# A change to a kernel

A Trainium2 kernel in Tile for eight cores. Each change is traced through the code before it is run; then its result is given, and at the end why.

## The inputs

From the reference program:

~~~python
D_MODEL = 1024
BATCH = 1
SEQ = 256
DEPTH = 1
DEC_BATCH = 1
DEC_SEQ = 1024
PAST_LEN = 128
HEAD_DIM = 64
A_HEADS = 8
A_KV_HEADS = 2
A_WINDOW = 128
B_GROUPS = ((128, 1), (512, 4), (2048, 16))
B_HEADS_PER_GROUP = 4
B_HEADS = B_HEADS_PER_GROUP * len(B_GROUPS)
N_BIAS_HEADS = A_HEADS + B_HEADS
REL_BUCKETS = 32
REL_MAX_DISTANCE = 1024
D_FF = 4 * D_MODEL
A_Q = A_HEADS * HEAD_DIM
A_KV = A_KV_HEADS * HEAD_DIM
B_W = B_HEADS * HEAD_DIM
B_OUT = B_HEADS_PER_GROUP * HEAD_DIM
IN_COLS = A_Q + 2 * A_KV + 3 * B_W + 2 * D_MODEL
RMS_EPS = 1e-6
NEG_INF = -1e30
kernel_name = 'hybrid_gated_window_dilated_encoder'
_drawn_inputs = setup_float32
def setup_float32(seed: int = 0) -> dict:
    key = jax.random.key(0)
    ks = jax.random.split(key, 14)
    def nrm(k, shape, scale):
        return scale * jax.random.normal(k, shape, jnp.float32)
    return {
        'x_prompt': nrm(ks[0], (BATCH, SEQ, D_MODEL), 1.0),
        'x_sample': nrm(ks[1], (DEC_BATCH, DEC_SEQ, D_MODEL), 1.0),
        'rel_bias': nrm(ks[2], (REL_BUCKETS, N_BIAS_HEADS), 0.5),
        'g_mix': 1.0 + nrm(ks[3], (DEPTH, D_MODEL), 0.05),
        'w_in': nrm(ks[4], (DEPTH, D_MODEL, IN_COLS), D_MODEL ** -0.5),
        'b_gate': nrm(ks[5], (DEPTH, 2 * D_MODEL), 0.1),
        'w_branch_a': nrm(ks[6], (DEPTH, A_Q, D_MODEL), A_Q ** -0.5),
        'w_branch_b': nrm(ks[7], (DEPTH, B_OUT, D_MODEL), B_OUT ** -0.5),
        'w_out': nrm(ks[8], (DEPTH, D_MODEL, D_MODEL), D_MODEL ** -0.5),
        'attn_sink': nrm(ks[9], (DEPTH, A_HEADS), 0.5),
        'g_mlp': 1.0 + nrm(ks[10], (DEPTH, D_MODEL), 0.05),
        'w_up': nrm(ks[11], (DEPTH, D_MODEL, D_FF), D_MODEL ** -0.5),
        'w_down': nrm(ks[12], (DEPTH, D_FF, D_MODEL), D_FF ** -0.5),
        'g_final': 1.0 + nrm(ks[13], (D_MODEL,), 0.05),
    }
def setup_float32(seed=0):
    import zlib
    import numpy as np
    out = dict(_drawn_inputs(seed))
    spreads = {}
    factors = {'g_mix': 6.058, 'b_gate': 8.0, 'attn_sink': 8.0, 'g_mlp': 4.64}
    for name, (base, spread) in spreads.items():
        noise = np.random.default_rng([zlib.crc32(name.encode()), seed]).standard_normal(out[name].shape)
        drawn = base * np.exp(spread * noise) if base else spread * noise
        out[name] = __import__('jax').numpy.asarray(drawn.astype(out[name].dtype))
    for name, factor in factors.items():
        out[name] = (out[name] * factor).astype(out[name].dtype)
    return out
def setup_inputs():
    return {k: jnp.asarray(v).astype(jnp.bfloat16) for k, v in setup_float32(0).items()}
~~~

## The kernel

This version passes the check below.

~~~python
import numpy as np
import ml_dtypes
from concourse import mybir
import concourse.bass as bass
from concourse.masks import make_identity
BF = mybir.dt.bfloat16
F16 = mybir.dt.float16
F32 = mybir.dt.float32
ACT = mybir.ActivationFunctionType
ALU = mybir.AluOpType
GROUPS = [list(range(8))]
D = 1024
W = 512
C = 256
NEG = -8.0e30
EPS = 1e-6
def input_shard_spec():
    return {}
def _bucket(rel):
    half, max_exact = 16, 8
    n = np.abs(rel)
    large = max_exact + (np.log(np.maximum(n, 1) / max_exact) / np.log(1024 / max_exact) * (half - max_exact)).astype(np.int32)
    large = np.minimum(large, half - 1)
    return (np.where(rel > 0, half, 0) + np.where(n < max_exact, n, large)).astype(np.int32)
def _lines():
    d = np.arange(W) - C
    out = np.zeros((33, 9, W), np.float32)
    def put(i, steps, valid, scale):
        b = _bucket(steps * scale)
        for x in range(W):
            if valid[x]:
                out[b[x], i, x] = 8.0
            else:
                out[32, i, x] = NEG
    put(0, 2 * d - 1, np.abs(2 * d - 1) <= 64, 1)
    put(1, 2 * d, np.abs(2 * d) <= 64, 1)
    put(2, 2 * d + 1, np.abs(2 * d + 1) <= 64, 1)
    put(3, d, np.abs(d) <= 128, 1)
    put(4, 2 * d, np.abs(2 * d) <= 64, 4)
    put(5, 2 * d + 1, np.abs(2 * d + 1) <= 64, 4)
    put(6, d // 2, (d % 2 == 0) & (np.abs(d // 2) <= 64), 16)
    put(7, d // 2, (d % 2 == 0) & (np.abs(d // 2) <= 64), 4)
    put(8, d // 8, (d % 8 == 0) & (np.abs(d // 8) <= 64), 16)
    return out.reshape(33, 9 * W).astype(ml_dtypes.bfloat16)
LINE_COL = [1, 1, 0, 2, 2, 3, 2, 3]
def kernel(tc, ins, outs):
    nc = tc.nc
    xs_d, xp_d = ins["x_sample"][0], ins["x_prompt"][0]
    w_in, w_a, w_b, w_o = ins["w_in"][0], ins["w_branch_a"][0], ins["w_branch_b"][0], ins["w_out"][0]
    w_up, w_dn = ins["w_up"][0], ins["w_down"][0]
    onehot_d = nc.inline_tensor(_lines(), name="bias_onehot")
    blk = (np.arange(128)[:, None] % 32 == np.arange(128)[None, :] % 32).astype(np.float32)
    blk_d = nc.inline_tensor(blk, name="blk_ones")
    lines_d = nc.dram_tensor("bias_lines", [8, W], BF)
    pid = nc.sync.partition_id()
    pa = nc.scalar.partition_id()
    as_, aj_ = pa % 2, pa // 2
    pg = nc.gpsimd.partition_id()
    from contextlib import ExitStack
    with ExitStack() as st, nc.allow_non_contiguous_dma(reason="small vectors"):
        cst = st.enter_context(tc.sbuf_pool(name="cst", bufs=1))
        wk = st.enter_context(tc.sbuf_pool(name="wk", bufs=1))
        rg = st.enter_context(tc.sbuf_pool(name="rg", bufs=1))
        ps = st.enter_context(tc.psum_pool(name="ps", bufs=1))
        L0 = 81920
        def pmm(*a, **k):
            return tc.keep_in_program_order(nc.tensor.matmul(*a, **k))
        def ptp(*a, **k):
            return tc.keep_in_program_order(nc.tensor.transpose(*a, **k))
        def p_tr(dt=BF):
            return ps.tile([128, 512 if dt == F32 else 1024], dt, name="ptr", tag="tr", bufs=2)
        def p_mm():
            return ps.tile([128, 512], F32, name="pmm", tag="mm", bufs=2)
        def p_s():
            return ps.tile([128, 512], F32, name="pss", tag="s", bufs=2)
        xo1 = cst.tile([128, D], BF, name="xo1")
        xo2 = cst.tile([32, D], BF, name="xo2")
        nc.sync.dma_start(out=xo1[:], in_=xs_d[bass.ds(pid * 128, 128), :])
        nc.sync.dma_start(out=xo2[:], in_=xp_d[bass.ds(pid * 32, 32), :])
        tab = cst.tile([33, 4], BF, name="tab")
        nc.vector.memset(tab[:], 1.0)
        oneh = rg.tile([33, 8 * W], BF, name="oneh", offset=L0 + 40960)
        snk_b = cst.tile([128, 1], BF, name="snk_b")
        vec = cst.tile([8, 128], BF, name="vec")
        vec2 = cst.tile([24, 128], BF, name="vec2")
        vdma = nc.gpsimd.dma_start(out=vec[0:8, :], in_=ins["g_mix"][0].rearrange("(a b) -> a b", b=128))
        ident = cst.tile([128, 128], BF, name="ident")
        make_identity(nc, ident[:])
        for out, in_ in ((tab[0:32, 0:1], ins["rel_bias"][:, bass.ds(pa, 1)]),
                         (tab[0:32, 1:4], ins["rel_bias"][:, bass.ds(aj_ + 8, 3, step=4)]),
                         (oneh[:, 0:2 * W], onehot_d[:, bass.ds((1 - as_) * W, 2 * W)]),
                         (oneh[:, 2 * W:8 * W], onehot_d[:, 3 * W:9 * W])):
            tc.keep_in_program_order(nc.scalar.dma_start(out=out, in_=in_))
        ident16 = cst.tile([128, 128], F16, name="ident16")
        nc.vector.tensor_copy(ident16[:], ident[:])
        ident2 = cst.tile([128, 128], BF, name="ident2")
        nc.vector.tensor_scalar_mul(ident2[:], ident[:], 2.0)
        mhalf = cst.tile([128, 1], F32, name="mhalf")
        nc.vector.memset(mhalf[:], -0.5)
        zer = cst.tile([1, 512], BF, name="zer")
        nc.vector.memset(zer[:], 0.0)
        slots = list(range(10)) + list(range(10)) + list(range(10, 17)) + [0, 1, 2]
        nxt = [0]
        def wchunk():
            n = nxt[0]
            nxt[0] += 1
            return rg.tile([128, 4096], BF, name=f"ch{n}", offset=8192 * slots[n])
        def load(out, in_, after=()):
            d = nc.sync.dma_start(out=out, in_=in_)
            tc.keep_in_program_order(d)
            hold_for(d, after)
            return d
        def hold_for(d, after):
            for e in after:
                tc.add_manual_dep(d.ins, e.ins.name, mybir.DependencyInfo(mybir.DependencyClass.Sync, mybir.DependencyReason.DATA), reason="keep the DMA queue short for the exchange")
        qcols = [(0, 256), (512, 768), (1536, 2304), (1024, 1280), (1792, 2048), (2560, 2816)]
        qch = []
        def load_q(g, after=()):
            t = wchunk()[:].rearrange("p (a k f) -> p a k f", a=2, k=8)
            for i, c0 in enumerate(qcols[g]):
                for h in range(2):
                    load(t[:, i, 4 * h:4 * h + 4, :], w_in[512 * h:512 * h + 512, c0:c0 + 256].rearrange("(k p) f -> p k f", p=128), after)
                qch.append(t[:, i])
        gch = []
        def load_g(g, after=()):
            t = wchunk()[:].rearrange("p (k f) -> p k f", k=8)
            for h in range(4):
                load(t[:, 2 * h:2 * h + 2, :], w_in[256 * h:256 * h + 256, 3072 + 512 * g:3584 + 512 * g].rearrange("(k p) f -> p k f", p=128), after)
            gch.append(t)
        for g in range(4):
            load_q(g)
        hT = cst.tile([128, 8, 160], F16, name="hT")
        pvv = p_tr()
        ptp(pvv[:, 0:8], vec[:], ident[0:8, 0:8])
        gT = cst.tile([128, 8], BF, name="gT")
        nc.vector.tensor_copy(gT[:], pvv[:, 0:8])
        for x, p, c0 in ((xo1, 128, 0), (xo2, 32, 128)):
            junk = wk.tile([128, D], BF, name="junk", tag="junk", bufs=1)
            ss = wk.tile([128, 1], F32, name="ss", tag="ss", bufs=2)
            nc.scalar.activation(junk[0:p], x[:], ACT.Square, accum_out=ss[0:p])
            rs = wk.tile([128, 1], F32, name="rs", tag="rs", bufs=2)
            nc.gpsimd.tensor_scalar(rs[0:p], ss[0:p], EPS * D, None, op0=ALU.add)
            nc.gpsimd.tensor_tensor(out=rs[0:p], in0=rs[0:p], in1=mhalf[0:p], op=ALU.pow)
            xh = rg.tile([128, D], F16, name="xh", tag="xh", bufs=2, offset=L0 + 49152)
            nc.vector.tensor_scalar(xh[0:p], x[:], rs[0:p], 32.0, op0=ALU.mult, op1=ALU.mult)
            for h in range(2):
                pt = p_tr(F16)
                for k in range(4):
                    kk = 4 * h + k
                    ptp(pt[:, p * k:p * k + p], xh[0:p, 128 * kk:128 * kk + 128], ident16[0:p, 0:p])
                nc.vector.tensor_tensor(out=hT[:, 4 * h:4 * h + 4, c0:c0 + p], in0=pt[:, 0:4 * p].rearrange("p (k f) -> p k f", k=4),
                                        in1=gT[:, 4 * h:4 * h + 4].unsqueeze(2).to_broadcast([128, 4, p]), op=ALU.mult)
        for out, in_ in ((vec2[0:8, :], ins["g_mlp"][0].rearrange("(a b) -> a b", b=128)), (vec2[8:24, :], ins["b_gate"][0].rearrange("(a b) -> a b", b=128)),
                         (snk_b[:], ins["attn_sink"][:, bass.ds(pg, 1)].to_broadcast([128, 1]))):
            tc.keep_in_program_order(nc.gpsimd.dma_start(out=out, in_=in_))
        lines = rg.tile([128, 2, W], BF, name="lines", offset=L0 + 53248)
        for t in range(2):
            pl = p_s()
            for c in range(4):
                i = 4 * t + c
                pmm(pl[32 * c:32 * c + 32, :], lhsT=tab[:, LINE_COL[i]:LINE_COL[i] + 1].to_broadcast([33, 32]), rhs=oneh[:, i * W:(i + 1) * W], start=True, stop=True, tile_position=(0, 32 * c))
            nc.vector.tensor_copy(lines[:, t, :], pl[:])
        nc.gpsimd.dma_start(out=lines_d.rearrange("(t c) w -> c t w", c=4), in_=lines[0:128:32])
        def skew(li, f0, nf):
            return bass.AP(tensor=lines_d, offset=li * W + C + f0 - 127, ap=[[1, 128], [1, nf]])
        flip = cst.tile([128, 128], BF, name="flip")
        nc.gpsimd.memset(flip[:], 0.0)
        nc.gpsimd.affine_select(out=flip[:], in_=flip[:], compare_op=ALU.not_equal, fill=1.0, base=-127, pattern=[[1, 128]], channel_multiplier=1)
        gq = nc.gpsimd
        TR = rg.tile([128, 1664], BF, name="TR", offset=L0 + 36864)
        TT = cst.tile([128, 1664], BF, name="TT")
        def multi(li, f0, nl, nf):
            return bass.AP(tensor=lines_d, offset=li * W + C + f0 - 127, ap=[[1, 128], [W, nl], [1, nf]])
        gq.dma_start(out=TR[:, 0:384], in_=skew(2, -128, 384))
        gq.dma_start(out=TR[:, 384:896].rearrange("p (a f) -> p a f", a=2), in_=multi(0, -64, 2, 256))
        gq.dma_start(out=TR[:, 896:1024], in_=skew(4, -1, 128))
        gq.dma_start(out=TR[:, 1024:1280].rearrange("p (a f) -> p a f", a=2), in_=multi(3, 0, 2, 128))
        gq.dma_start(out=TR[:, 1280:1664].rearrange("p (a f) -> p a f", a=3), in_=multi(5, 0, 3, 128))
        TA = TT[:, 0:384]
        T1 = TT[:, 384:896].rearrange("p (a k) -> p k a", a=2)
        T2 = [TT[:, 1024:1280].rearrange("p (a k) -> p a k", a=2), TT[:, 896:1152].rearrange("p (a k) -> p a k", a=2)]
        T3, TP2, TP3 = TT[:, 1280:1408], TT[:, 1408:1536], TT[:, 1536:1664]
        nsink = cst.tile([128, 1], F32, name="nsink")
        nc.vector.tensor_scalar_mul(nsink[:], snk_b[:], -1.0)
        snd1 = rg.tile([128, 8, 480], F16, name="snd1", offset=L0)
        snd2 = rg.tile([128, 8, 240], F16, name="snd2", offset=L0 + 7680)
        r1 = rg.tile([128, 8, 480], F16, name="r1", offset=L0 + 11520)
        r2 = rg.tile([128, 8, 240], F16, name="r2", offset=L0 + 19200)
        def rd(h, out, in_):
            if h == 0:
                return nc.scalar.copy(out, in_)
            return nc.vector.tensor_copy(out, in_)
        def qkv(pc):
            for _ in qkv_steps(pc):
                pass
            return qdone[pc]
        qdone = {}
        def qkv_steps(pc):
            last = qdone[pc] = []
            pq = p_mm()
            for m in range(2):
                if m:
                    yield
                for k in range(8):
                    pmm(pq[:, 160 * m:160 * m + 160], lhsT=qch[pc][:, k, 128 * m:128 * m + 128], rhs=hT[:, k, :], start=(k == 0), stop=(k == 7))
            split = pc in (4, 5, 10, 11)
            for hf in range(2):
                src = pq[64 * hf:64 * hf + 64, 0:320]
                e = hf if split else pc % 2
                if pc < 2:
                    last[:] = [rd(e, snd1[0:64, 4 * pc + hf:4 * pc + hf + 3:2, 0:160], src.rearrange("p (m f) -> p m f", m=2))]
                elif pc == 2:
                    for m in range(2):
                        last[:] = [rd(e, snd1[0:64, 4 * hf:4 * hf + 4, 160 + 160 * m:320 + 160 * m], src[:, 160 * m:160 * m + 160].unsqueeze(1).to_broadcast([64, 4, 160]))]
                elif pc in (4, 5):
                    c = 160 * (pc - 3)
                    for m in range(2):
                        d = 4 * m + 2 * hf
                        last.append(rd(e, snd1[64:128, d:d + 2, c:c + 160], src[:, 160 * m:160 * m + 160].unsqueeze(1).to_broadcast([64, 2, 160])))
                else:
                    if pc == 3:
                        o, c = snd1[64:128], 0
                    else:
                        r0 = 64 * ((pc - 6) % 2)
                        o, c = snd2[r0:r0 + 64], 80 * ((pc - 6) // 2)
                    for m in range(2):
                        d = 4 * m + 2 * hf
                        last.append(rd(e, o[:, d:d + 2, c:c + 80], src[:, 160 * m:160 * m + 160].rearrange("p (i two) -> p two i", two=2)))
        def exchange(dst, src):
            with tc.collective(replica_groups=GROUPS, shared_outs=[dst[:]], sems=1) as cc:
                (rsem,) = cc.sems
                inc = cc.remote_dma_broadcast_einops(dst[:], src[:], remote_sem=rsem, rearrange="R P S F -> S P R F")
                cc.wait_inc(rsem, inc, acquire=[dst[:]])
        nc.gpsimd.memset(snd1[64:128, :, 80:160], 0.0)
        send = cst.tile([128, 8, 160], BF, name="send")
        nc.gpsimd.memset(send[64:128, :, 80:160], 0.0)
        recv = cst.tile([128, 8, 160], BF, name="recv")
        done = [qkv(pc) for pc in range(6)]
        exchange(r1, snd1)
        load_q(4)
        load_q(5, done[4] + done[5])
        done = []
        for pc in range(6, 8):
            qkv(pc)
        pvv = p_tr()
        ptp(pvv[:, 0:24], vec2[:], ident[0:24, 0:24])
        hg = cst.tile([128, 8], F32, name="hg")
        nc.vector.tensor_scalar_mul(hg[:], pvv[:, 0:8], 0.5)
        hb = cst.tile([128, 16], F32, name="hb")
        nc.vector.tensor_scalar_mul(hb[:], pvv[:, 8:24], 0.5)
        for i, (lo, hi) in enumerate(((0, 384), (384, 896), (896, 1280), (1280, 1664))):
            pl = p_s()
            pmm(pl[:, 0:hi - lo], lhsT=flip[:], rhs=TR[:, lo:hi], start=True, stop=True)
            nc.scalar.copy(TT[:, lo:hi], pl[:, 0:hi - lo])
        load_g(0)
        load_g(1)
        QC = rg.tile([128, 768], F16, name="QC", offset=L0 + 23040)
        QK23 = rg.tile([128, 3, 640], F16, name="QK23", offset=L0 + 24576)
        VP = rg.tile([128, 256], F16, name="VP", offset=L0 + 28416)
        VV = rg.tile([128, 10, 128], F16, name="VV", offset=L0 + 28928)
        V23 = rg.tile([128, 5, 128], F16, name="V23", offset=L0 + 31488)
        def prep1():
            nc.vector.tensor_copy(QC[64:128, 0:512].rearrange("p (r f) -> p r f", r=8), r1[64:128, :, 0:64])
            nc.vector.tensor_copy(QC[64:128, 512:640].rearrange("p (r f) -> p r f", r=8), r1[64:128, :, 64:80])
            nc.vector.tensor_copy(QC[0:64, 512:768].rearrange("p (r f) -> p r f", r=8), r1[0:64, :, 128:160])
            nc.vector.tensor_copy(VP[:].rearrange("p (r f) -> p r f", r=8), r1[:, :, 448:480])
            for g in range(3):
                pt = p_tr(F16)
                n = 4 if g < 2 else 2
                for i in range(n):
                    src = r1[:, 4 * g + i, 320:448] if g < 2 else VP[:, 128 * i:128 * i + 128]
                    ptp(pt[:, 128 * i:128 * i + 128], src, ident16[:])
                rd(g % 2, VV[:, 4 * g:4 * g + n, :], pt[:, 0:128 * n].rearrange("p (a f) -> p a f", a=n))
        def prep2():
            v = r2[:].rearrange("p r (c f) -> p c r f", c=3)
            for c in range(3):
                nc.vector.tensor_copy(QK23[:, c, 0:512].rearrange("p (r f) -> p r f", r=8), v[:, c, :, 0:64])
            for c in range(3):
                nc.vector.tensor_copy(QK23[:, c, 512:640].rearrange("p (r f) -> p r f", r=8), v[:, c, :, 64:80])
            pt = p_tr(F16)
            for a in range(5):
                src = QK23[:, 2, a:512:4] if a < 4 else QK23[:, 2, 512:640]
                ptp(pt[:, 128 * a:128 * a + 128], src, ident16[:])
            nc.scalar.copy(V23[:], pt[:, 0:640].rearrange("p (a f) -> p a f", a=5))
        evac_ctr = [0]
        def evac(dst, src):
            evac_ctr[0] += 1
            if evac_ctr[0] % 3 == 0:
                nc.vector.tensor_copy(dst, src)
            else:
                nc.scalar.copy(dst, src)
        def p_transpose(P, nk, dg):
            pt = p_tr(F32)
            for i in range(nk):
                pmm(pt[:, 128 * i:128 * i + 128], lhsT=P[:, 128 * i:128 * i + 128], rhs=dg[:], start=True, stop=True)
            PT = rg.tile([128, 4, 128], BF, name="PT", tag="PT", bufs=4, offset=L0 + 32768)
            evac(PT[:, 0:nk, :], pt[:, 0:128 * nk].rearrange("p (n f) -> p n f", n=nk))
            return PT
        def diag(col):
            dg = wk.tile([128, 128], BF, name="dg", tag="dg", bufs=4)
            nc.vector.tensor_scalar_mul(dg[:], ident[:], col)
            return dg
        oA = ps.tile([128, 512], F32, name="oA", tag="oA", bufs=1)
        oB = ps.tile([128, 512], F32, name="oB", tag="oB", bufs=1)
        stA, stT = {}, {}
        def a_geom(b):
            prompt = b >= 8
            q0, nblk = (b - 8, 2) if prompt else (b, 8)
            lo, hi = max(q0 - 1, 0), min(q0 + 1, nblk - 1)
            nk = hi - lo + 1
            n = 128 * nk
            return prompt, q0, lo, hi, nk, n, 128 * (lo - (q0 - 1))
        def a_s(b):
            prompt, q0, lo, hi, nk, n, f0 = a_geom(b)
            sp = p_s()
            if prompt:
                pmm(sp[:, 0:n], lhsT=QC[0:64, 512 + 128 * q0:640 + 128 * q0], rhs=r1[0:64, :, 288:320], start=True, stop=True)
            else:
                pmm(sp[:, 0:n], lhsT=r1[0:64, b, 0:128], rhs=r1[0:64, lo:hi + 1, 160:288], start=True, stop=True)
            S = rg.tile([128, 512], F32, name="SA", tag="SA", bufs=3, offset=L0 + 36864)
            nc.vector.tensor_copy(S[:, n:n + 1], nsink[:])
            m = wk.tile([128, 1], F32, name="mA", tag="mA", bufs=4)
            nc.vector.tensor_tensor_reduce(out=S[:, 0:n], in0=sp[:, 0:n], in1=TA[:, f0:f0 + n], scale=-0.125, scalar=nsink[:], op0=ALU.add, op1=ALU.min, accum_out=m[:])
            P = rg.tile([128, 512], BF, name="PA", tag="PA", bufs=3, offset=L0 + 43008)
            den = wk.tile([128, 1], F32, name="denA", tag="denA", bufs=4)
            nc.scalar.activation(P[:, 0:n + 1], S[:, 0:n + 1], ACT.Exp, bias=m[:], scale=-1.0, accum_out=den[:])
            nc.vector.reciprocal(den[:], den[:])
            stA[b] = P, diag(den[:])
        def a_t(b):
            nk = a_geom(b)[4]
            P, dg = stA.pop(b)
            stT[b] = p_transpose(P, nk, dg)
        def a_v(b):
            prompt, q0, lo, hi, nk, n, f0 = a_geom(b)
            PT = stT.pop(b)
            o = oB if b // 4 != 1 else oA
            c = 128 * (b % 4)
            for i in range(nk):
                pmm(o[0:64, c:c + 128], lhsT=VV[:, (8 if prompt else 0) + lo + i, 0:64], rhs=PT[:, i, :], start=(i == 0), stop=(i == nk - 1))
            if b == 3 or b == 7:
                nc.vector.tensor_copy(send[0:64, b - 3:b + 1, 0:128], o[0:64, :].rearrange("p (c f) -> p c f", c=4))
        mB = cst.tile([128, 8], F32, name="mB")
        mR0 = cst.tile([128, 4], F32, name="mR0")
        stt = cst.tile([128, 8, 2], BF, name="stt")
        denB = cst.tile([128, 8], F32, name="denB")
        P1 = rg.tile([128, 4, 512], BF, name="P1", offset=L0 + 46080)
        PR = rg.tile([128, 4, 384], BF, name="PR", offset=L0 + 50176)
        def b1_geom(b):
            lo = max(128 * b - 64, 0)
            hi = min(128 * b + 192, 512)
            return lo, hi - lo, lo - (128 * b - 64)
        def s_b1(b):
            lo, n, f0 = b1_geom(b)
            sp = p_s()
            pmm(sp[:, 0:2 * n], lhsT=QC[64:128, 128 * b:128 * b + 128], rhs=r1[64:128, lo // 64:(lo + n) // 64, 160:288], start=True, stop=True)
            S = rg.tile([128, 512], F32, name="SA", tag="SA", bufs=3, offset=L0 + 36864)
            nc.vector.tensor_tensor_reduce(out=S[:, 0:2 * n].rearrange("p (k a) -> p k a", a=2), in0=sp[:, 0:2 * n].rearrange("p (k a) -> p k a", a=2), in1=T1[:, f0:f0 + n, :],
                                           scale=-0.125, scalar=3.0e38, op0=ALU.add, op1=ALU.min, accum_out=mB[:, b:b + 1])
            nc.vector.tensor_copy(stt[:, b, 0:1], mB[:, b:b + 1])
            nc.scalar.activation(P1[:, b, 0:2 * n], S[:, 0:2 * n], ACT.Exp, bias=stt[:, b, 0:1], scale=-1.0, accum_out=denB[:, b:b + 1])
        def s_r(a):
            rho, hi = a % 2, a // 2
            sp = p_s()
            spv = sp[:, 0:256].rearrange("p (a f) -> p a f", a=2)
            kk = QK23[0:64, 1, 0:512].rearrange("p (n c) -> p c n", c=4)[:, rho::2, :]
            pmm(spv, lhsT=QK23[0:64, 0, a:512:4], rhs=kk, start=True, stop=True)
            S = rg.tile([128, 512], F32, name="SA", tag="SA", bufs=3, offset=L0 + 36864)
            nc.vector.tensor_tensor_reduce(out=S[:, 0:256].rearrange("p (a f) -> p a f", a=2), in0=spv, in1=T2[hi], scale=-0.125, scalar=3.0e38,
                                           op0=ALU.add, op1=ALU.min, accum_out=mR0[:, a:a + 1])
            sp = p_s()
            pmm(sp[:, 0:128], lhsT=QK23[64:128, 0, a:512:4], rhs=QK23[64:128, 1, a:512:4], start=True, stop=True)
            nc.vector.tensor_tensor_reduce(out=S[:, 256:384], in0=sp[:, 0:128], in1=T3, scale=-0.125, scalar=mR0[:, a:a + 1],
                                           op0=ALU.add, op1=ALU.min, accum_out=mB[:, 4 + a:5 + a])
            nc.vector.tensor_copy(stt[:, 4 + a, 0:1], mB[:, 4 + a:5 + a])
            nc.scalar.activation(PR[:, a, :], S[:, 0:384], ACT.Exp, bias=stt[:, 4 + a, 0:1], scale=-1.0, accum_out=denB[:, 4 + a:5 + a])
        wB = cst.tile([128, 8], F32, name="wB")
        stJ = []
        def joint1():
            nc.vector.tensor_copy(stt[:, :, 1], denB[:])
            q1, q2 = p_s(), p_s()
            for b in range(4):
                pmm(q1[0:2, 128 * b:128 * b + 128], lhsT=stt[:, b, :], rhs=ident[:], start=True, stop=True)
            for a in range(4):
                pmm(q2[0:2, a:512:4], lhsT=stt[:, 4 + a, :], rhs=ident[:], start=True, stop=True)
            t1 = wk.tile([2, 512], BF, name="mrow", tag="mrow")
            nc.scalar.copy(t1[:], q1[0:2, :])
            t2 = wk.tile([2, 512], BF, name="mrow2", tag="mrow2")
            nc.vector.tensor_copy(t2[:], q2[0:2, :])
            stJ.extend((t1, t2))
        def joint2():
            t1, t2 = stJ
            cb = p_s()
            for b in range(4):
                pmm(cb[:, 2 * b:2 * b + 2], lhsT=t2[:, 128 * b:128 * b + 128], rhs=ident[0:2, 0:2], start=True, stop=True)
            for a in range(4):
                pmm(cb[:, 8 + 2 * a:10 + 2 * a], lhsT=t1[:, a:512:4], rhs=ident[0:2, 0:2], start=True, stop=True)
            cx = wk.tile([128, 8, 2], F32, name="cx", tag="cx")
            nc.vector.tensor_copy(cx[:], cb[:, 0:16].rearrange("p (i c) -> p i c", c=2))
            nM = wk.tile([128, 8], F32, name="nM", tag="nM")
            ex = wk.tile([128, 2, 8], F32, name="ex", tag="ex")
            dn = wk.tile([128, 8], F32, name="dnB", tag="dnB")
            nc.vector.tensor_tensor(out=nM[:], in0=stt[:, :, 0], in1=cx[:, :, 0], op=ALU.min)
            nc.vector.tensor_tensor(out=ex[:, 0, :], in0=nM[:], in1=stt[:, :, 0], op=ALU.subtract)
            nc.vector.tensor_tensor(out=ex[:, 1, :], in0=nM[:], in1=cx[:, :, 0], op=ALU.subtract)
            nc.scalar.activation(ex[:], ex[:], ACT.Exp)
            nc.vector.tensor_tensor(out=nM[:], in0=ex[:, 0, :], in1=denB[:], op=ALU.mult)
            nc.vector.tensor_tensor(out=dn[:], in0=ex[:, 1, :], in1=cx[:, :, 1], op=ALU.mult)
            nc.vector.tensor_tensor(out=dn[:], in0=nM[:], in1=dn[:], op=ALU.add)
            nc.vector.reciprocal(dn[:], dn[:])
            nc.vector.tensor_tensor(out=wB[:], in0=ex[:, 0, :], in1=dn[:], op=ALU.mult)
        def pv_init():
            pmm(oB[64:128, :], lhsT=zer[:, 0:64], rhs=zer[:], start=True, stop=False, skip_group_check=True, tile_position=(0, 64))
        def t_b1(b):
            stT["b", b] = p_transpose(P1[:, b, :], b1_geom(b)[1] // 64, diag(wB[:, b:b + 1]))
        def v_b1(b):
            lo, n, f0 = b1_geom(b)
            PT = stT.pop(("b", b))
            for i in range(n // 64):
                pmm(oB[64:128, 128 * b:128 * b + 128], lhsT=VV[:, lo // 64 + i, 64:128], rhs=PT[:, i, :], start=False, stop=False, skip_group_check=True, tile_position=(0, 64))
        def t_r(a):
            stT["r", a] = p_transpose(PR[:, a, :], 3, diag(wB[:, 4 + a:5 + a]))
        def v_r(a):
            rho, last = a % 2, a == 3
            PT = stT.pop(("r", a))
            vs = [V23[:, rho, 0:64], V23[:, rho + 2, 0:64], V23[:, a, 64:128]]
            for i in range(3):
                pmm(oB[64:128, a:512:4], lhsT=vs[i], rhs=PT[:, i, :], start=False, stop=(last and i == 2), skip_group_check=True, tile_position=(0, 64))
        def fin_b():
            return nc.vector.tensor_copy(send[64:128, :, 0:64], oB[64:128, :].rearrange("p (c f) -> p c f", c=8))
        def p_s_():
            S = rg.tile([128, 512], F32, name="SA", tag="SA", bufs=3, offset=L0 + 36864)
            m1 = wk.tile([128, 3], F32, name="mP", tag="mP")
            sp = p_s()
            pmm(sp[:, 0:256], lhsT=QC[64:128, 512:640], rhs=r1[64:128, :, 288:320], start=True, stop=True)
            nc.vector.tensor_tensor_reduce(out=S[:, 0:256].rearrange("p (k a) -> p k a", a=2), in0=sp[:, 0:256].rearrange("p (k a) -> p k a", a=2), in1=T1[:, 64:192, :], scale=-0.125, scalar=3.0e38,
                                           op0=ALU.add, op1=ALU.min, accum_out=m1[:, 0:1])
            for g, T in ((0, TP2), (1, TP3)):
                sp = p_s()
                r0 = 64 * g
                pmm(sp[:, 0:128], lhsT=QK23[r0:r0 + 64, 0, 512:640], rhs=QK23[r0:r0 + 64, 1, 512:640], start=True, stop=True)
                nc.vector.tensor_tensor_reduce(out=S[:, 256 + 128 * g:384 + 128 * g], in0=sp[:, 0:128], in1=T, scale=-0.125, scalar=m1[:, g:g + 1],
                                               op0=ALU.add, op1=ALU.min, accum_out=m1[:, g + 1:g + 2])
            P = rg.tile([128, 512], BF, name="PA", tag="PA", bufs=3, offset=L0 + 43008)
            den = wk.tile([128, 1], F32, name="denA", tag="denA", bufs=4)
            nc.scalar.activation(P[:], S[:], ACT.Exp, bias=m1[:, 2:3], scale=-1.0, accum_out=den[:])
            nc.vector.reciprocal(den[:], den[:])
            stA["p"] = P, diag(den[:])
        def p_t():
            P, dg = stA.pop("p")
            stT["p"] = p_transpose(P, 4, dg)
        def p_v():
            PT = stT.pop("p")
            vs = [VV[:, 8, 64:128], VV[:, 9, 64:128], V23[:, 4, 0:64], V23[:, 4, 64:128]]
            for i in range(4):
                pmm(oA[64:128, 0:128], lhsT=vs[i], rhs=PT[:, i, :], start=(i == 0), stop=(i == 3), tile_position=(0, 64))
            nc.vector.tensor_copy(send[0:64, :, 128:160], oB[0:64, 0:256].rearrange("p (c f) -> p c f", c=8))
            nc.scalar.copy(send[64:128, :, 64:80], oA[64:128, 0:128].rearrange("p (c f) -> p c f", c=8))
        gt = cst.tile([128, 16, 160], BF, name="gt")
        def gate_steps(m0):
            pg_ = p_mm()
            for i in range(2):
                if i:
                    yield
                m_ = m0 + i
                for k in range(8):
                    pmm(pg_[:, 160 * i:160 * i + 160], lhsT=gch[m_ // 4][:, k, 128 * (m_ % 4):128 * (m_ % 4) + 128],
                                     rhs=hT[:, k, :], start=(k == 0), stop=(k == 7))
            for i in range(2):
                nc.scalar.activation(gt[:, m0 + i, :], pg_[:, 160 * i:160 * i + 160], ACT.Tanh, bias=hb[:, m0 + i:m0 + i + 1], scale=0.5)
        fill = []
        def qkv_fill():
            for pc in range(8, 12):
                yield from qkv_steps(pc)
                yield
            exchange(r2, snd2)
            load_g(2, qdone[10] + qdone[11])
            load_g(3)
            for m in range(0, 16, 2):
                yield from gate_steps(m)
                yield
        filler = qkv_fill()
        def f(n=1):
            for _ in range(n):
                next(filler, None)
        prep1()
        S = [(a_s, 0), (s_b1, 0), (a_s, 1), (s_b1, 1), (a_s, 2), (s_b1, 2), (a_s, 3), (s_b1, 3), (a_s, 4), (a_s, 5), (a_s, 6), (a_s, 7), (a_s, 8), (a_s, 9)]
        todo = []
        for t, (fn, b) in enumerate(S):
            fn(b)
            if fn is a_s:
                todo += [(t + 2, a_t, b), (t + 3, a_v, b)]
            for item in [x for x in todo if x[0] <= t]:
                item[1](item[2])
                todo.remove(item)
            f(1)
        todo = [(fn, b) for _, fn, b in sorted(todo, key=lambda x: x[0])]
        def more(n=1):
            for _ in range(n):
                if todo:
                    fn, b = todo.pop(0)
                    fn(b)
        prep2()
        for a in range(4):
            s_r(a)
            more()
            f()
        p_s_()
        joint1()
        more()
        f(2)
        p_t()
        joint2()
        more(9)
        f(1)
        pv_init()
        p_v()
        f(2)
        t_b1(0)
        t_r(0)
        for i in range(4):
            v_b1(i)
            if i < 3:
                t_b1(i + 1)
            v_r(i)
            if i < 3:
                t_r(i + 1)
        last_evac = fin_b()
        exchange(recv, send)
        f(99)
        wbr0, wbr1 = wchunk(), wchunk()
        brc = []
        for h, t in enumerate((wbr0, wbr1)):
            tv = t[:].rearrange("p (k f) -> p k f", k=4)
            load(tv[0:64], w_a[256 * h:256 * h + 256, :].rearrange("(k p) f -> p k f", p=64))
            if h == 0:
                load(tv[64:128], w_b.rearrange("(k p) f -> p k f", p=64))
            brc.append(tv)
        oc = []
        for h in range(2):
            tv = wchunk()[:].rearrange("p (k f) -> p k f", k=4)
            for q in range(4):
                r0 = 512 * h + 128 * q
                load(tv[:, q, :], w_o[r0:r0 + 128, :], [last_evac] if h == 1 and q == 0 else ())
            oc.append(tv)
        upc, dnc = [], []
        for g in range(8):
            tv = wchunk()[:].rearrange("p (k f) -> p k f", k=8)
            for h in range(4):
                load(tv[:, 2 * h:2 * h + 2, :], w_up[256 * h:256 * h + 256, 512 * g:512 * g + 512].rearrange("(k p) f -> p k f", p=128))
            upc.append(tv)
        gf = cst.tile([128, D], BF, name="gf")
        gfp = cst.tile([128, 256], BF, name="gfp")
        blk1 = cst.tile([128, 128], F32, name="blk1")
        load(gf[:], ins["g_final"][None, :].to_broadcast([128, D]))
        for c in range(4):
            load(gfp[32 * c:32 * c + 32, :], ins["g_final"][None, 256 * c:256 * c + 256].to_broadcast([32, 256]))
        load(blk1[:], blk_d[:, :])
        mg = cst.tile([128, 8, 160], BF, name="mg")
        for m0 in (0, 3, 6):
            nm = min(3, 8 - m0)
            ua, ub = p_mm(), p_s()
            for i in range(nm):
                mt = m0 + i
                oa = ua[:, 160 * i:160 * i + 160]
                ob = ub[:, 160 * i:160 * i + 160]
                ms = slice(128 * mt, 128 * mt + 128)
                for R in range(8):
                    nc.tensor.matmul(oa, lhsT=brc[R // 4][0:64, R % 4, ms], rhs=recv[0:64, R, :], start=(R == 0), stop=(R == 7))
                for par in range(2):
                    for j in range(4):
                        nc.tensor.matmul(ob[:, par:160:2], lhsT=brc[0][64:128, j, ms], rhs=recv[64:128, 2 * j + par, 0:80], start=(j == 0), stop=(j == 3))
            n = 160 * nm
            ta = wk.tile([128, 480], BF, name="ta", tag="ta", bufs=2)
            tb = wk.tile([128, 480], BF, name="tb", tag="tb", bufs=2)
            nc.vector.scalar_tensor_tensor(out=ta[:, :n], in0=gt[:, m0:m0 + nm, :].rearrange("p a f -> p (a f)"), scalar=1.0, in1=ua[:, :n], op0=ALU.add, op1=ALU.mult)
            nc.vector.scalar_tensor_tensor(out=tb[:, :n], in0=gt[:, 8 + m0:8 + m0 + nm, :].rearrange("p a f -> p (a f)"), scalar=1.0, in1=ub[:, :n], op0=ALU.add, op1=ALU.mult)
            nc.vector.tensor_tensor(out=mg[:, m0:m0 + nm, :].rearrange("p a f -> p (a f)"), in0=ta[:, :n], in1=tb[:, :n], op=ALU.add)
        x2g = cst.tile([128, 8, 160], BF, name="x2g")
        x2b = cst.tile([128, 8, 160], BF, name="x2b")
        for m0 in (0, 3, 6):
            nm = min(3, 8 - m0)
            px = p_mm()
            for i in range(nm):
                mt = m0 + i
                ms = slice(128 * mt, 128 * mt + 128)
                o = px[:, 160 * i:160 * i + 160]
                for k in range(8):
                    nc.tensor.matmul(o, lhsT=oc[k // 4][:, k % 4, ms], rhs=mg[:, k, :], start=(k == 0), stop=False)
                nc.tensor.matmul(o[:, 0:128], lhsT=xo1[:, ms], rhs=ident2[:], start=False, stop=False)
                nc.tensor.matmul(o[:, 128:160], lhsT=xo2[:, ms], rhs=ident2[0:32, 0:32], start=False, stop=True)
            for i in range(nm):
                nc.scalar.mul(x2g[:, m0 + i, :], px[:, 160 * i:160 * i + 160], hg[:, m0 + i:m0 + i + 1])
            nc.vector.tensor_scalar_mul(x2b[:, m0:m0 + nm, :].rearrange("p a f -> p (a f)"), px[:, :160 * nm], 0.5)
        xr1 = cst.tile([128, D], BF, name="xr1")
        xr2 = cst.tile([128, 256], BF, name="xr2")
        pt = p_tr()
        for k in range(8):
            nc.tensor.transpose(pt[:, 128 * k:128 * k + 128], x2b[:, k, 0:128], ident[:])
        nc.scalar.copy(xr1[:], pt[:])
        pt = p_tr()
        for k in range(8):
            c = k // 2
            nc.tensor.transpose(pt[32 * c:32 * c + 32, 128 * (k % 2):128 * (k % 2) + 128], x2b[:, k, 128:160], ident[:], tile_position=(0, 32 * c))
        nc.scalar.copy(xr2[:], pt[:, 0:256])
        def rstat(src, n, name, pw, cross):
            junk = wk.tile([128, D], BF, name="junk", tag="junk", bufs=1)
            ss = wk.tile([128, 1], F32, name=name, tag=name)
            nc.scalar.activation(junk[:, :n], src, ACT.Square, accum_out=ss[:])
            r = wk.tile([128, 1], F32, name=name + "r", tag=name + "r")
            if cross:
                pr = ps.tile([128, 512], F32, name="oA", tag="oA", bufs=1)
                nc.tensor.matmul(pr[:, 0:1], lhsT=blk1[:], rhs=ss[:], start=True, stop=True)
                nc.vector.tensor_scalar(r[:], pr[:, 0:1], 1.0 / D, EPS, op0=ALU.mult, op1=ALU.add)
            else:
                nc.vector.tensor_scalar(r[:], ss[:], 1.0 / D, EPS, op0=ALU.mult, op1=ALU.add)
            if pw == -1.0:
                nc.vector.reciprocal(r[:], r[:])
            else:
                nc.gpsimd.tensor_tensor(out=r[:], in0=r[:], in1=mhalf[:], op=ALU.pow)
            return r
        r1 = rstat(xr1[:], D, "s1", -1.0, False)
        r2 = rstat(xr2[:], 256, "s2", -1.0, True)
        for g in range(8):
            tv = wchunk()[:].rearrange("p (k f) -> p k f", k=4)
            for q in range(4):
                r0 = 512 * g + 128 * q
                load(tv[:, q, :], w_dn[r0:r0 + 128, :])
            dnc.append(tv)
        aT = cst.tile([128, 32, 160], BF, name="aT")
        for m0 in range(0, 32, 3):
            nm = min(3, 32 - m0)
            pu = p_mm()
            for i in range(nm):
                mt = m0 + i
                for k in range(8):
                    nc.tensor.matmul(pu[:, 160 * i:160 * i + 160], lhsT=upc[mt // 4][:, k, 128 * (mt % 4):128 * (mt % 4) + 128], rhs=x2g[:, k, :], start=(k == 0), stop=(k == 7))
            n = 160 * nm
            ur = wk.tile([128, 480], BF, name="ur", tag="ur", bufs=2)
            nc.scalar.activation(ur[:, :n], pu[:, :n], ACT.Relu)
            nc.vector.tensor_tensor(out=aT[:, m0:m0 + nm, :].rearrange("p a f -> p (a f)"), in0=ur[:, :n], in1=ur[:, :n], op=ALU.mult)
        pd = [p_s(), p_s()]
        for k in range(32):
            for h in range(2):
                nc.tensor.matmul(pd[h][:], lhsT=aT[:, k, 0:128], rhs=dnc[k // 4][:, k % 4, 512 * h:512 * h + 512], start=(k == 0), stop=(k == 31))
        pd2 = ps.tile([128, 512], F32, name="oB", tag="oB", bufs=1)
        for k in range(32):
            for c in range(4):
                nc.tensor.matmul(pd2[32 * c:32 * c + 32, 0:256], lhsT=aT[:, k, 128:160], rhs=dnc[k // 4][:, k % 4, 256 * c:256 * c + 256], start=(k == 0), stop=(k == 31), tile_position=(0, 32 * c))
        y1f = wk.tile([128, D], F32, name="y1f", tag="y1f")
        for h in range(2):
            nc.vector.scalar_tensor_tensor(out=y1f[:, 512 * h:512 * h + 512], in0=pd[h][:], scalar=r1[:], in1=xr1[:, 512 * h:512 * h + 512], op0=ALU.mult, op1=ALU.add)
        f1 = rstat(y1f[:], D, "s3", -0.5, False)
        y1 = cst.tile([128, D], BF, name="y1")
        nc.vector.scalar_tensor_tensor(out=y1[:], in0=y1f[:], scalar=f1[:], in1=gf[:], op0=ALU.mult, op1=ALU.mult)
        y2f = wk.tile([128, 256], F32, name="y2f", tag="y2f")
        nc.vector.scalar_tensor_tensor(out=y2f[:], in0=pd2[:, 0:256], scalar=r2[:], in1=xr2[:], op0=ALU.mult, op1=ALU.add)
        f2 = rstat(y2f[:], 256, "s4", -0.5, True)
        y2 = cst.tile([128, 256], BF, name="y2")
        nc.vector.scalar_tensor_tensor(out=y2[:], in0=y2f[:], scalar=f2[:], in1=gfp[:], op0=ALU.mult, op1=ALU.mult)
        pieces = [(y1[:, 0:512], 512), (y1[:, 512:1024], 512), (y2[:], 256)]
        op_v = outs[0][0].rearrange("(r p) d -> p r d", p=32)
        for i, (src, n) in enumerate(pieces):
            al = rg.tile([128, 8, n], BF, name=f"ally{i}", offset=8192 * (3 + i))
            with tc.collective(replica_groups=GROUPS, shared_outs=[al[:]], sems=1) as cc:
                (rsem,) = cc.sems
                inc = cc.remote_dma_broadcast_einops(al[:], src, remote_sem=rsem, repeat="R P F -> S P R F")
                cc.wait_inc(rsem, inc, acquire=[al[:]])
            if i < 2:
                nc.sync.dma_start(out=outs[1][0].rearrange("(r p) d -> p r d", p=128)[:, :, 512 * i:512 * i + 512], in_=al[:])
            else:
                for c in range(4):
                    nc.scalar.dma_start(out=op_v[:, :, 256 * c:256 * c + 256], in_=al[32 * c:32 * c + 32])
~~~

## The check

Each version is built for the chip and then run in the instruction-level simulator with its race detector on. The run must end, and the outputs must be finite and agree with the reference within bounds. A version can fail by a data race, a semaphore race, a deadlock, NaN or inf, wrong values, a read of memory that it has not written, or a refusal by the build. The simulator fills memory that was never written with NaN and refuses most reads of bytes that still belong to an earlier tile. Tile gives a tile its slot at its first write; tiles of one tag take their slots in the order in which the code first writes them, while other ready work may be reordered; a deadlock over slots is found when the kernel is built. The race detector takes semaphore waits and drains, with what follows from them, as order. Queue order serves between TensorE's matmuls and transposes, except in the row-tile case below; on another engine it does not order a compute instruction's write after an earlier compute instruction's read, whatever the distance. It also counts as data races, when nothing orders them, two engines on one PSUM bank and 32-partition quadrant, reads included; two matmuls from different row tiles of one tiling mode into one bank and quadrant; and two Pool instructions in which different Q7 cores both read or both write the same 16 partitions, the cores being counted from each operand's start partition. A wait on an engine's compute instruction covers its earlier compute instructions. Most reads of SBUF or PSUM bytes last written under another tensor's name are refused, padding included.

## Change 1, to the kernel above

~~~diff
--- before.py
+++ after.py
@@ -3,6 +3,7 @@
 from concourse import mybir
 import concourse.bass as bass
 from concourse.masks import make_identity
+from concourse.replica_groups import get_cc_xor_peer_info
 BF = mybir.dt.bfloat16
 F16 = mybir.dt.float16
 F32 = mybir.dt.float32
@@ -130,6 +131,9 @@
         for g in range(4):
             load_q(g)
         hT = cst.tile([128, 8, 160], F16, name="hT")
+        for _ in range(12):
+            pz = p_mm()
+            pmm(pz[:, :], lhsT=zer[:, 0:128], rhs=zer[:], start=True, stop=True)
         pvv = p_tr()
         ptp(pvv[:, 0:8], vec[:], ident[0:8, 0:8])
         gT = cst.tile([128, 8], BF, name="gT")
@@ -493,13 +497,14 @@
                 item[1](item[2])
                 todo.remove(item)
             f(1)
+            if t == 12:
+                prep2()
         todo = [(fn, b) for _, fn, b in sorted(todo, key=lambda x: x[0])]
         def more(n=1):
             for _ in range(n):
                 if todo:
                     fn, b = todo.pop(0)
                     fn(b)
-        prep2()
         for a in range(4):
             s_r(a)
             more()
@@ -540,7 +545,7 @@
             tv = wchunk()[:].rearrange("p (k f) -> p k f", k=4)
             for q in range(4):
                 r0 = 512 * h + 128 * q
-                load(tv[:, q, :], w_o[r0:r0 + 128, :], [last_evac] if h == 1 and q == 0 else ())
+                load(tv[:, q, :], w_o[r0:r0 + 128, :])
             oc.append(tv)
         upc, dnc = [], []
         for g in range(8):
@@ -657,16 +662,22 @@
         f2 = rstat(y2f[:], 256, "s4", -0.5, True)
         y2 = cst.tile([128, 256], BF, name="y2")
         nc.vector.scalar_tensor_tensor(out=y2[:], in0=y2f[:], scalar=f2[:], in1=gfp[:], op0=ALU.mult, op1=ALU.mult)
-        pieces = [(y1[:, 0:512], 512), (y1[:, 512:1024], 512), (y2[:], 256)]
-        op_v = outs[0][0].rearrange("(r p) d -> p r d", p=32)
-        for i, (src, n) in enumerate(pieces):
-            al = rg.tile([128, 8, n], BF, name=f"ally{i}", offset=8192 * (3 + i))
-            with tc.collective(replica_groups=GROUPS, shared_outs=[al[:]], sems=1) as cc:
-                (rsem,) = cc.sems
-                inc = cc.remote_dma_broadcast_einops(al[:], src, remote_sem=rsem, repeat="R P F -> S P R F")
-                cc.wait_inc(rsem, inc, acquire=[al[:]])
-            if i < 2:
-                nc.sync.dma_start(out=outs[1][0].rearrange("(r p) d -> p r d", p=128)[:, :, 512 * i:512 * i + 512], in_=al[:])
-            else:
-                for c in range(4):
-                    nc.scalar.dma_start(out=op_v[:, :, 256 * c:256 * c + 256], in_=al[32 * c:32 * c + 32])
+        ally1 = rg.tile([128, 8, D], BF, name="ally1", offset=8192 * 3)
+        ally2 = rg.tile([128, 8, 256], BF, name="ally2", offset=8192 * 5)
+        def route(arm, r):
+            info = get_cc_xor_peer_info(arm.logical - arm.logical % 8 + r, r, node_id_4=arm.node_id_4)
+            return info.peer_pid, info.peer_routing_id, info.peer_dma_mask
+        with tc.collective(replica_groups=GROUPS, shared_outs=[ally1[:], ally2[:]], sems=2) as cc:
+            for al, y, sem in ((ally1, y1, cc.sems[0]), (ally2, y2, cc.sems[1])):
+                for arm in tc.SwitchCoreId([mybir.EngineType.Pool]):
+                    r = arm.logical % 8
+                    to, rid, mask = route(arm, r)
+                    cc.remote_dma(al[:, r, :], y[:], remote_sem=sem, pid=to, routing_id=rid, dma_engine_mask=mask)
+                    if r == 0:
+                        cc.wait_inc(sem, sum(route(arm, q)[2].bit_count() for q in range(8)), acquire=[al[:]])
+                if al is ally1:
+                    nc.sync.dma_start(out=outs[1][0].rearrange("(r p) d -> p r d", p=128), in_=al[:])
+                else:
+                    op_v = outs[0][0].rearrange("(r p) d -> p r d", p=32)
+                    for c in range(4):
+                        nc.scalar.dma_start(out=op_v[:, :, 256 * c:256 * c + 256], in_=al[32 * c:32 * c + 32])
~~~

### Trace

1. The hunks, in order.
   - The import of `get_cc_xor_peer_info` touches no memory.
   - Twelve zero matmuls `pmm(pz[:, :], lhsT=zer[:, 0:128], rhs=zer[:], ...)` run through tag `mm` (2 banks).
   - `prep2()` moves from after the S loop to the end of trip `t == 12`. It reads `r2`, writes `QK23` and `V23`, and uses one `tr` bank.
   - The first `w_o` load of half 1 loses its hold on `last_evac`.
   - The ending is replaced. Three broadcast collectives into `ally0..2` become one collective with 2 semaphores, into `ally1` [128, 8, 1024] at 24576 and `ally2` [128, 8, 256] at 40960, with a per-core `remote_dma` and a wait under `if r == 0`.

2. Warm-up matmuls. `zer` is [1, 512] BF, set by `nc.vector.memset(zer[:], 0.0)` before them. The output is 128 x 512 fp32 = 2 KiB, exactly one bank, K = 1 and M = 128, which is legal. Trips 0, 1, 2 and 11 take slots 0, 1, 0 and 1. No tile has a reader, so each slot frees once its matmul is done, and the only writers are TensorE instructions kept in program order.
   Could the bits left set spoil `pq`? Its groups begin with `start=(k == 0)`, and per the Trainium skill's PSUM page the first matmul with that flag clears the bank's bits and overwrites. The group at m = 1 clears the bits of columns 0:160 too, but that group is already complete and its data stays. The evacuation reads columns 0:320, all written under `pq`.

3. `prep2` at t = 12: has `exchange(r2, snd2)` been emitted by then? Each trip ends with `f(1)`. For pc 8..11, `qkv_steps` yields once and the filler once more, two calls per pc. Calls 1 and 2 serve pc 8, and call 8 completes pc 11. Call 9, at t = 8, runs `exchange(r2, snd2)`. At t = 12, thirteen calls have been made, so `r2` has its writer and its `acquire` before the read. The `snd2` writers, pc 6 to 11, all come earlier.

4. Does the earlier place hit live bytes or a slot cycle? `QK23` spans L0+24576 to L0+28416 (3 x 640 x 2 = 3840 B). `V23` spans L0+31488 to L0+32768 (1280 B). `VP`, `VV` and `PT` sit beside these without overlap.
   The `pt` of `prep2` is evacuated by `nc.scalar.copy(V23[:], ...)` directly, and each `tr` tile of `p_transpose` is evacuated within its own call, so no `tr` bank is held across it. The open gate tile belongs to `mm`. TensorE waits there for `r2`, whose senders need only work already emitted on every core. That wait cannot close a cycle with a_s(9).

5. The lost hold. Its reason string is `"keep the DMA queue short for the exchange"`. The destination is chunk n = 13, slot 3, whose former tenant is chunk 3 (`qch` pc 6 and 7). Tile orders the load after those matmuls through the tile's release. `last_evac` writes `send`, which that load does not touch, so no data dependence goes with the line.

6. Ending, space. `ally1` takes 8 x 1024 x 2 = 16384 B, slots 3 and 4. `ally2` takes 8 x 256 x 2 = 4096 B, in slot 5. Before, `ally0..2` held the same range, so there is no growth. The previous tenants are ch13 (second half of `w_o`), ch14 and ch15 (first two `w_up` chunks). Their last reads are the `px` and `pu` matmuls, which precede `y1`. The names `ally1` and `ally2` are new owners of these bytes.

7. Who writes `ally1` on each core? The arm for core c sets `r = arm.logical % 8` and calls `route(arm, r)`, which is `get_cc_xor_peer_info(arm.logical - arm.logical % 8 + r, r, ...)`. The first argument is the core's own number; the second is the xor, by the function's name.
   - Core 0: 0 xor 0 = 0, so it sends y to itself, into `al[:, 0, :]`.
   - Core 3: 3 xor 3 = 0, so it sends to core 0, into `al[:, 3, :]`.
   - Core 7: 7 xor 7 = 0, so it sends to core 0, into `al[:, 7, :]`.

   All eight slices go to core 0. The helper's body is not printed, but the sum `sum(route(arm, q)[2].bit_count() for q in range(8))`, taken only at `r == 0`, agrees: it counts the engines of eight senders to one receiver. The removed `remote_dma_broadcast_einops` delivered to every core.

8. Core 0's wait. `sem` starts fresh per piece (`cc.sems[0]`, `cc.sems[1]`), so increments of `y1` and `y2` do not mix. Eight senders add their mask counts, and the wait asks for the sum. Whether each remote DMA adds exactly its mask's count is decided in unprinted code. If it does, core 0 reads eight landed slices.

9. Who reads `ally1` on the other cores? The store `nc.sync.dma_start(out=outs[1][0].rearrange(...), in_=al[:])` stands under `if al is ally1`, outside the `SwitchCoreId` loop and outside `if r == 0`. It is in every core's stream. The same holds for the four `nc.scalar.dma_start` stores of `ally2`.
   On core 3 the arm issues one send and no wait. Nothing on that core writes `ally1` locally, and by step 7 no remote DMA targets it. The SP store then reads all 16384 B per partition of slots 3 and 4, which were last written by the loads of ch13 and ch14.

10. Does any line close that? `shared_outs=[ally1[:], ally2[:]]` declares the buffers but moves no data. `acquire=[al[:]]` belongs to the wait that only core 0 executes; it can satisfy Tile's build-time tracking without filling the bytes elsewhere. No memset of either tile exists. Under the check's terms, most reads of bytes last written under another tensor's name are refused. Were the bytes allowed, cores 1 to 7 would store weights into their outputs, which matters only if those outputs are compared.

11. Could it be a data race first? On cores 1 to 7 no remote write arrives in `ally1`, so there is no such write to race with. Operands of the sends are legal: `y1` [128, 1024] matches `al[:, r, :]`, and `y2` [128, 256] likewise. `y1` and `y2` are written on VectorE before the Pool send, and Tile tracks that dependence.

12. Weighing. The warm-up, the moved `prep2` and the dropped hold all close. The one fault is the unconditional store of a buffer that only core 0 receives. It occurs on every schedule on seven cores, and the refused read of an earlier tile's bytes is met before any comparison. The remaining doubt is whether cores other than 0 are held to that rule. The forecast is a read of memory that still holds another tile's data.

Verdict before the run: it reads memory that it has not written, or goes out of bounds (chance of passing: 27 in 100).

### Result

The version read memory that it had not written, or went out of bounds.

~~~text
concourse.bass_interp.WorkerFailure: Worker process crashed during simulation: 4 (exit code 1), 5 (exit code 1)
Worker 4 raised RuntimeError: Attempt to read data for sbuf tensor ally2_2109 (id: 223) accessed memory that's potentially conflicting with
- ch15_1223 (line 108, id: 165)
(The other workers' errors are in this exception's `raised`, and on stderr.)
~~~

## Trying a fix

Step 9 found this fault: worker 4's refused read of `ally2_2109` is the unconditional `nc.scalar.dma_start`, and `ch15_1223` is the chunk last written in slot 5. The `ally1` store has the same slip. Both must run only in the receiving core's arm, after its count, on the switched Pool engine.

~~~diff
--- before.py
+++ after.py
@@ -676,8 +676,8 @@
                     if r == 0:
                         cc.wait_inc(sem, sum(route(arm, q)[2].bit_count() for q in range(8)), acquire=[al[:]])
-                if al is ally1:
-                    nc.sync.dma_start(out=outs[1][0].rearrange("(r p) d -> p r d", p=128), in_=al[:])
-                else:
-                    op_v = outs[0][0].rearrange("(r p) d -> p r d", p=32)
-                    for c in range(4):
-                        nc.scalar.dma_start(out=op_v[:, :, 256 * c:256 * c + 256], in_=al[32 * c:32 * c + 32])
+                        if al is ally1:
+                            nc.gpsimd.dma_start(out=outs[1][0].rearrange("(r p) d -> p r d", p=128), in_=al[:])
+                        else:
+                            op_v = outs[0][0].rearrange("(r p) d -> p r d", p=32)
+                            for c in range(4):
+                                nc.gpsimd.dma_start(out=op_v[:, :, 256 * c:256 * c + 256], in_=al[32 * c:32 * c + 32])
~~~

Only core 0 now reads either buffer, inside the arm whose announced count covers all eight senders, so the refused read disappears on the other cores. Pool's wait for the first piece needs only sends already issued in every core's first switch, so no cycle arises. Space is unchanged. The main risk is that outputs of cores 1 to 7 are compared too, since those cores now store nothing; the masks' counts remain a smaller doubt. Chance of passing: 66 in 100.

The patched version passed the check.

The run confirms that the two confined stores close the refused read; the patched version was not run on a chip. The patch cures the fault and keeps the gather. It also shows that the check does not need stores from cores 1 to 7. "Both must run … on the switched Pool engine" is false of the engine: another engine named in the switch would serve. Given up: on core 0 the `ally2` send now stands on Pool behind the `ally1` store and its wait.

## Why change 1 failed

An access after the join waits for the largest count that any arm announced, but the join itself raises the count on the cores whose arm announced less. Their stores therefore go ahead although no data has come. Before the change, `remote_dma_broadcast_einops` filled the receive tiles of every core, so its unconditional stores read landed data everywhere.

On a chip, by the code, the seven other cores would store old weights in their outputs; whether those copies count is not printed. Not run.

The trace in hindsight. The forecast was right. Step 9 decided it, with step 7, which sends every slice to core 0.

Step 10 is false in "the wait that only core 0 executes": `cc.wait_inc` executes nothing by default and only declares a gain; later accesses to the `acquire` buffers wait. The recounted numbers hold: thirteen filler calls by t = 12, 16384 B and 4096 B, slots 3 to 5.

The result settles the doubt left in step 12, whether cores other than 0 are held to the rule: worker 4 was. Worker 5 crashed too, but its error is not printed. Step 7 guessed the helper's routing from its name; step 8 left the mask counts to unprinted code. The patched version keeps both lines and passed, and it passed with no store on cores 1 to 7, which step 10 had left open.

To carry over. When a broadcast becomes a send to one core, check that every read of the receive buffer, stores included, is confined to the core that receives, not only the announced count.
